# A change to a kernel

A Trainium2 kernel in raw Bass. Each change is traced through the code before it is run; then its result is given, and at the end why.

## The inputs

From the reference program:

~~~python
D_MODEL = 1024
BATCH = 1
SEQ = 256
DEPTH = 2
GRID_W = 64
SSM_WIDTH = D_MODEL
SSM_GROUP = 16
SSM_GROUPS = SSM_WIDTH // SSM_GROUP
SSM_STATE = 64
SSM_DIRS = 2
LOG_STEP_MIN = math.log(1e-3)
LOG_STEP_MAX = math.log(1e-1)
N_HEADS = 16
N_KV_HEADS = 4
HEAD_DIM = D_MODEL // N_HEADS
Q_PER_KV = N_HEADS // N_KV_HEADS
ROPE_AXIS_DIM = HEAD_DIM // 2
ROPE_THETA = 10000.0
ATTN_BLOCK = 128
QKV_WIDTH = (N_HEADS + 2 * N_KV_HEADS) * HEAD_DIM
D_FF = ((8 * D_MODEL // 3 + 127) // 128) * 128
N_EXPERTS = 8
TOP_K = 2
D_FF_EXPERT = 7 * D_MODEL // 2
N_EVEN = (DEPTH + 1) // 2
N_ODD = DEPTH // 2
NORM_EPS = 1e-6
kernel_name = "hybrid_s5_axial_gqa_moe_encoder"
~~~

The reference program's inputs, by name, type and shape:

~~~text
x: float32 [1, 256, 1024]
norm_gains: float32 [2, 4, 1024]
ssm_w_in: float32 [1, 1024, 1024]
ssm_lambda_re: float32 [1, 2, 64, 64]
ssm_lambda_im: float32 [1, 2, 64, 64]
ssm_log_step: float32 [1, 2, 64]
ssm_b_re: float32 [1, 2, 64, 64, 16]
ssm_b_im: float32 [1, 2, 64, 64, 16]
ssm_c_re: float32 [1, 2, 64, 16, 64]
ssm_c_im: float32 [1, 2, 64, 16, 64]
ssm_d: float32 [1, 1024]
ssm_w_glu: float32 [1, 1024, 1024]
ssm_w_out: float32 [1, 1024, 1024]
ffn_w_gate: float32 [1, 1024, 2816]
ffn_w_up: float32 [1, 1024, 2816]
ffn_w_down: float32 [1, 2816, 1024]
attn_w_qkv: float32 [1, 1024, 1536]
attn_q_gain: float32 [1, 64]
attn_k_gain: float32 [1, 64]
attn_w_out: float32 [1, 1024, 1024]
moe_w_router: float32 [1, 1024, 8]
moe_w_gate: float32 [1, 8, 1024, 3584]
moe_w_up: float32 [1, 8, 1024, 3584]
moe_w_down: float32 [1, 8, 3584, 1024]
~~~

## The kernel

This version passes the check below. Parts that the changes do not touch are left out, as marked.

~~~python
import concourse.bass as bass
from concourse import mybir
from contextlib import ExitStack
WIDE = (144, 256)
def hybrid_trunk(nc, x_in, norm_gains, ssm_w_in, ssm_lambda_re, ssm_lambda_im, ssm_log_step,
                 ssm_b_re, ssm_b_im, ssm_c_re, ssm_c_im, ssm_d, ssm_w_glu, ssm_w_out,
                 ffn_w_gate, ffn_w_up, ffn_w_down, attn_w_qkv, attn_q_gain, attn_k_gain,
                 attn_w_out, moe_w_router, moe_w_gate, moe_w_up, moe_w_down,
                 rope_cos, rope_sin, out, stop=99):
    f32, i32 = mybir.dt.float32, mybir.dt.int32
    ALU, ACT, AX = mybir.AluOpType, mybir.ActivationFunctionType, mybir.AxisListType
    MUL, ADD, SUB = ALU.mult, ALU.add, ALU.subtract
    P = 128
    SEQ, D = x_in.shape[1], x_in.shape[2]
    NT, KD = SEQ // P, D // P
    DIRS, GROUPS, ST = ssm_lambda_re.shape[1:]
    GC = D // GROUPS
    CH = P // GC
    NC = SEQ // CH
    GP = GROUPS // 2
    DG = DIRS * GP
    NPOW = CH + 1
    SB = 4
    NB = DG // SB
    EPS = 1e-6
    IW = 256
    ITEM = KD * IW
    SLOTS = 21
    FF_STEPS = ffn_w_gate.shape[2] // IW
    EXP, EFF = moe_w_gate.shape[1], moe_w_gate.shape[3]
    EX_STEPS = EFF // IW
# ... lines 32 to 37 left out
    assert HALF * 3 == SLOTS and EX_STEPS == 2 * HALF and CH * GC == P and NC * CH == SEQ
    ctx = ExitStack()
    with ctx:
# ... lines 41 to 43 left out
        def sg(name):
            if name not in sems:
                sems[name] = ctx.enter_context(nc.semaphore(name))
            return sems[name]
# ... lines 48 to 52 left out
        k_scr = nc.dram_tensor("k_scr", (GROUPS, GC, 15 * GC), f32, kind="Internal").ap()
        def at(off, *shape):
            n = 1
            for s in shape:
                n *= s
            assert off + n <= BIGW
            v = big[:, off:off + n]
            if len(shape) == 1:
                return v
            names = "abcd"[:len(shape)]
            return v.rearrange(f"p ({' '.join(names)}) -> p {' '.join(names)}",
                               **{names[i]: shape[i] for i in range(len(shape) - 1)})
# ... lines 65 to 74 left out
        def slot(n):
            return at((n % SLOTS) * ITEM, KD, IW)
        def slot_down(n):
            return at((n % SLOTS) * ITEM, 2, D)
        RA, RDS, RC, REZ, RB = 0, 8192, 20480, 28672, 36864
        X_, HT, N1, R8_ = 45056, 47104, 49152, 51200
        x = at(X_, NT, D)
        hT = at(HT, KD, SEQ)
        nat = at(N1, NT, D)
        nat_flat = at(N1, NT * D)
        post_gain = at(R8_, D)
        w_in = at(RA, 4, KD, IW)
        xbd = at(RA, 2, DG, 2, NC)
        u_grp = at(RA, GROUPS, CH, GC)
        u_tok = at(RB, CH, D)
        w_glu = at(RB, 4, KD, IW)
        w_out0 = at(REZ, 4, KD, IW)
        bbar = at(RDS, 2, DG + 1, GC)
        cP = at(RDS + 2080, 2, DG, GC)
        S_ = at(RDS + 4128, 2, DG, NC)
        bP = at(RDS + 4128, 2, DG, GC)
        pw = at(RDS + 8224, 2, NPOW, DG)
        pd = at(RDS + 9376, 2, NPOW, DG)
        def tmp(n):
            assert n < 27
            return at(RDS + 10528 + 64 * n, DG)
        yg = at(RDS + 4128, GROUPS, NC)
        gT = at(RDS + 4128 + 2048, KD, SEQ)
        mT = hT
        wt = [at(RC + 1024 * i, 2, SB, P) for i in range(2)]
        wm = [at(RC + 2048 + 1024 * i, SB, 2, P) for i in range(2)]
# ... lines 106 to 116 stand in the diff
        raw_g = at(REZ + 512, P)
        raw_s = at(REZ + 640, 2)
        raw_d = at(REZ + 704, GC)
# ... lines 120 to 129 stand in the diff
        kT = at(46080, NKV, SEQ)
        qT = hT
        k_dup = at(N1, NT, NKV, 2, HD)
        rope_m = [at(HT + 512 * i, NH, HD // 2) for i in range(4)]
        o_nat = qkv
        prob = [at(N1 + 512 * i, 2, SEQ) for i in range(2)]
        probT = [at(N1 + 1024 + 512 * i, 2, NT, P) for i in range(2)]
        rope_raw = at(52224, 2, NT, HD // 2)
        qk_gain = at(52352, 2, HD)
        rope_t = at(N1 + 1280, 2, 4, NT, HD // 2)
# ... lines 140 to 170 left out
        last_gain = at(((3 * FF_STEPS + QKV // IW + D // IW + EXP * 3 * EX_STEPS) % SLOTS) * ITEM, D)
# ... lines 172 to 175 left out
        w_in_v = [w[0].rearrange("(k p) n -> p k n", p=P) for w in (ssm_w_in, ssm_w_glu, ssm_w_out)]
        def cols(w, j):
            return w.rearrange("(k p) n -> p k n", p=P)[:, :, j * IW:(j + 1) * IW]
        def rows(w, j):
            return w[j * IW:(j + 1) * IW, :].rearrange("(f p) n -> p f n", p=P)
# ... lines 181 to 184 left out
        items += [cols(attn_w_qkv[0], j) for j in range(QKV // IW)]
        ITEM_WO = len(items)
        items += [cols(attn_w_out[0], j) for j in range(D // IW)]
# ... lines 188 to 199 left out
        def _(sp):
# ... lines 201 to 203 left out
            for i in range(2):
                sp.dma_start(raw_l[0:DG, i, :], lam_v[i]).then_inc(sg("lam_in"), 16)
            sp.dma_start(raw_s[0:DG, :], ssm_log_step[0].rearrange("d (g a) -> (d g) a", a=2)).then_inc(sg("lam_in"), 16)
            sp.dma_start(raw_g[0:64, :], norm_gains.rearrange("l n (k p) -> (l n k) p", p=P)).then_inc(sg("gain_in"), 16)
            sp.dma_start(raw_d[0:GROUPS, :], ssm_d[0].rearrange("(g s) -> g s", s=GC)).then_inc(sg("gain_in"), 16)
            for i, w in enumerate((ssm_b_re, ssm_b_im)):
                sp.dma_start(raw_b[0:DG, i, :, :], w[0].rearrange("d (g a) p s -> (d g) (a p) s", a=2)).then_inc(sg("b_in"), 16)
            for i, w in enumerate((ssm_c_re, ssm_c_im)):
                for a in range(2):
                    sp.dma_start(raw_c[0:DG, i, :, a * ST:(a + 1) * ST],
                                 w[0].rearrange("d (g a) s p -> a (d g) s p", a=2)[a]).then_inc(sg("c_in"), 16)
            for i in range(4):
                sp.dma_start(w_in[:, i, :, :], w_in_v[0][:, :, i * IW:(i + 1) * IW]).then_inc(sg(f"mix_w{i}"), 16)
            for t in range(NT):
                sp.wait_ge(sg("u_act"), t + 1)
                sp.wait_ge(sg("u_dve"), t + 1)
# ... lines 220 to 226 stand in the diff
            for j in range(SB):
                for a in range(2):
                    sp.dma_start(k_w[j, a], kall[32 * j:32 * j + GC, a, :, :, :].rearrange("p q t o -> p q (t o)")).then_inc(sg("k_stored"), 16)
            sp.wait_ge(sg("k_stored"), 16 * 2 * SB)
            sp.wait_ge(sg("y_state"), NB)
# ... lines 232 to 237 stand in the diff
            if stop <= 1:
                return
            for n, src in enumerate(items[:33] if stop == 2 else items):
                if n == 4:
                    sp.wait_ge(sg("m_ready"), 8)
                if n == 10:
                    sp.wait_ge(sg("gT_tr"), 4)
                if n == 14:
                    sp.wait_ge(sg("out0_done"), 1)
# ... lines 247 to 250 left out
                if n == SLOTS - 1:
                    sp.wait_ge(sg("x_done"), 2)
                    sp.dma_start(post_gain[:, :], norm_gains[0, 3:4, :].to_broadcast([P, D])).then_inc(sg("post_gain_in"), 16)
                    for i, w in enumerate((rope_cos, rope_sin)):
                        sp.dma_start(rope_raw[:, i], w.rearrange("(t p) f -> p t f", p=P)).then_inc(sg("rope_in"), 16)
                    for i, w in enumerate((attn_q_gain, attn_k_gain)):
                        sp.dma_start(qk_gain[:, i], w[0:1, :].to_broadcast([P, HD])).then_inc(sg("rope_in"), 16)
            if stop <= 2:
                return
            def moe_item(e, m):
                j, kind = divmod(m, 3)
                js = slice(j * IW, (j + 1) * IW)
# ... lines 263 to 275 left out
            sp.dma_start(post_gain[:, :], norm_gains[1, 1:2, :].to_broadcast([P, D])).then_inc(sg("post_gain_in"), 16)
# ... lines 277 to 290 left out
            sp.dma_start(post_gain[:, :], norm_gains[1, 2:3, :].to_broadcast([P, D])).then_inc(sg("post_gain_in"), 16)
# ... lines 292 to 300 left out
            sp.dma_start(last_gain[:, :], norm_gains[1, 3:4, :].to_broadcast([P, D])).then_inc(sg("last_gain_in"), 16)
# ... lines 302 to 309 left out
        def _(pool):
            step = [0]
            def link(ins):
                step[0] += 1
                ins.then_inc(sg("pool_step"), 1)
                pool.wait_ge(sg("pool_step"), step[0])
            link(pool.memset(ident[:, :], 0.0))
            pool.affine_select(out=ident[:, :], in_=ident[:, :], compare_op=ALU.not_equal, fill=1.0,
                               base=0, pattern=[[-1, P]], channel_multiplier=1).then_inc(sg("ident_ready"), 1)
            pool.memset(bbar[:, :, DG, :], 0.0).then_inc(sg("bbar_pad"), 1)
            link(pool.memset(nhalf[:, :], -0.5))
            def rstd_of(n):
                pool.wait_ge(sg("ms_ready"), n + 1)
                pool.tensor_tensor(rstd[:, :], msq[:, :], nhalf[:, 0:2], ALU.pow).then_inc(sg("rstd_ready"), 1)
            rstd_of(0)
            pool.wait_ge(sg("bbar_ready"), 1)
            for b in range(NB):
# ... lines 327 to 346 stand in the diff
            rstd_of(1)
            if stop <= 1:
                return
            rstd_of(2)
            rstd_of(3)
            if stop <= 2:
                return
            rstd_of(4)
# ... lines 355 to 378 left out
        def _(act):
            step = [0]
            def link(ins):
                step[0] += 1
                ins.then_inc(sg("act_step"), 1)
                act.wait_ge(sg("act_step"), step[0])
# ... lines 385 to 390 left out
            def sum_squares(sources):
                for t, src in enumerate(sources):
                    ins = act.activation(nat_sq(t, src), src, ACT.Square, accum_out=ssq[:, t:t + 1])
                    ins.then_inc(sg("ssq_ready"), 1)
            def hT_half(n, gain):
                for b in (0, 2):
                    act.wait_ge(sg("tr_ready"), 4 * n + b + 1)
                    for k in (2 * b, 2 * b + 1):
                        ins = act.activation(hT[:, k, :], ps[:, b, (k % 2) * SEQ:(k % 2 + 1) * SEQ], ACT.Copy,
                                             scale=1.0 if gain is None else gcol[:, gain * 8 + k:gain * 8 + k + 1])
                    ins.then_inc(sg("hT_ready"), 1)
# ... lines 402 to 405 left out
            act.activation(tmp(2), ps[:, 4, 128:192], ACT.Exp).then_inc(sg("step_ready"), 1)
            act.wait_ge(sg("ang_ready"), 1)
            act.activation(tmp(4), tmp(3), ACT.Exp).then_inc(sg("mag_ready"), 1)
            act.activation(tmp(7), tmp(5), ACT.Sin).then_inc(sg("mag_ready"), 1)
            act.activation(tmp(8), tmp(6), ACT.Sin).then_inc(sg("mag_ready"), 1)
            for i in range(2):
                act.wait_ge(sg("bc_tr"), 2 * i + 2)
                bank = 5 if i == 0 else 6
                for h in range(2):
                    act.activation(bP[:, i, :, 8 * h:8 * h + 8].rearrange("p g s -> p s g"),
                                   ps[:, 5 + h, :].rearrange("p (s g) -> p s g", g=DG), ACT.Copy).then_inc(sg("bc_out"), 1)
            for i in range(2):
                act.wait_ge(sg("bc_tr"), 4 + 2 * i + 2)
                for h in range(2):
                    act.activation(cP[:, i, :, 8 * h:8 * h + 8].rearrange("p g s -> p s g"),
                                   ps[:, 5 + h, :].rearrange("p (s g) -> p s g", g=DG), ACT.Copy).then_inc(sg("bc_out"), 1)
            act.wait_ge(sg("gain_tr"), 1)
            act.activation(gcol[:, :], ps[:, 7, 0:64], ACT.Copy).then_inc(sg("gcol_ready"), 1)
# ... lines 424 to 426 left out
            for k in range(NPOW):
                ins = act.activation(pd[:, :, k, :], pw[:, :, CH - k, :], ACT.Copy)
            ins.then_inc(sg("pd_ready"), 1)
            for t in range(NT):
                act.wait_ge(sg("u_mm"), t + 1)
                act.activation(nat[:, t, 0:512], ps[:, 2 * t, :], ACT.Copy).then_inc(sg("u_act"), 1)
            act.wait_ge(sg("u_tok_in"), 16 * NT * CH)
            GA = 28
            act.activation(u_grp[0:NC, 0:GA].rearrange("p g s i -> p s g i"),
                           u_tok[0:NC, :, 0:GA * GC].rearrange("p s (g i) -> p s g i", i=GC), ACT.Copy).then_inc(sg("u_grp_ready"), 1)
            for b in range(4):
                act.wait_ge(sg("uc_tr"), b + 1)
                act.activation(uc[:, 16 * b:16 * b + 16, :].rearrange("p g c -> p (g c)"), ps[:, b, :], ACT.Copy).then_inc(sg("uc_ready"), 1)
            for b in range(NB):
                if b >= 2:
                    act.wait_ge(sg("s_mm"), b - 1)
                for h in range(2):
                    act.wait_ge(sg("w_tr"), 2 * b + h + 1)
                    act.activation(wm[b % 2][:, 2 * h:2 * h + 2, :, :].rearrange("p g r q -> p (g r q)"),
                                   ps[:, 2 * (b % 2) + h, :], ACT.Copy).then_inc(sg("w_out_act"), 1)
                if b >= 1:
                    act.wait_ge(sg("s_mm"), b)
                    act.activation(S_[:, :, SB * (b - 1):SB * b, :].rearrange("p r g c -> p r (g c)"),
                                   ps[:, 4 + (b - 1) % 2, 0:256].rearrange("p (r x) -> p r x", r=2), ACT.Copy).then_inc(sg("s_out"), 1)
# ... lines 451 to 456 stand in the diff
                lo = CH - 1 if d == 0 else 0
                if d == 0:
                    ins = act.activation(kall[:, :, q, CH - 1:15, :],
                                         ps[:, 4 + 2 * (b % 2):6 + 2 * (b % 2), 0:P].rearrange("p a (t o) -> p a t o", o=GC), ACT.Copy)
                else:
                    ins = act.activation(kall[:, :, q, 0:CH - 1, :],
                                         ps[:, 4 + 2 * (b % 2):6 + 2 * (b % 2), 0:(CH - 1) * GC].rearrange("p a (t o) -> p a t o", o=GC), ACT.Copy)
                if d == 1:
# ... lines 465 to 470 stand in the diff
            for r in range(0, 16, 2):
                act.wait_ge(sg("g_tr"), r + 1)
                act.activation(g_tok[0:NC, :, 64 * r:64 * r + 64].rearrange("c t (g o) -> c g t o", o=GC),
                               ps[0:NC, 4 + r % 4, :].rearrange("c (g t o) -> c g t o", g=4, t=CH), ACT.Copy).then_inc(sg("g_tok_act"), 1)
            for b in (0, 2):
                act.wait_ge(sg("gT_tr"), b + 1)
                act.activation(gT[:, 2 * b:2 * b + 2, :].rearrange("p k (c t) -> p k t c", t=CH),
                               ps[:, b, :].rearrange("p (k t c) -> p k t c", k=2, t=CH), ACT.Copy).then_inc(sg("gT_ready"), 1)
# ... lines 479 to 498 left out
            act.wait_ge(sg("proj_done"), QKV // IW)
            act.wait_ge(sg("x_stored"), 16)
            act.activation(qkv[:, 0, :].rearrange("p (b n) -> p b n", b=3), ps[:, 0:3, :], ACT.Copy).then_inc(sg("qkv_act"), 1)
# ... lines 502 to 506 left out
            for b in (0, 2):
                act.wait_ge(sg("q_tr"), b + 1)
                act.activation(qT[:, 2 * b:2 * b + 2, :], ps[:, b, :].rearrange("p (k n) -> p k n", k=2), ACT.Copy).then_inc(sg("qT_ready"), 1)
            act.wait_ge(sg("k_tr"), 1)
            act.activation(kT[:, 0:2, :], ps[:, 4, :].rearrange("p (k n) -> p k n", k=2), ACT.Copy).then_inc(sg("qT_ready"), 1)
# ... lines 512 to 518 left out
            for b in (0, 2):
                act.wait_ge(sg("oT_tr"), b + 1)
                act.activation(hT[:, 2 * b:2 * b + 2, :], ps[:, b, :].rearrange("p (k n) -> p k n", k=2), ACT.Copy).then_inc(sg("hT_ready"), 1)
            act.wait_ge(sg("proj_done"), QKV // IW + D // IW)
# ... lines 523 to 530 left out
            def gathered(e, other, count):
                for b in (0, 2):
                    act.wait_ge(sg("gather_mm"), 4 * e + b + 1)
                    ins = act.activation(xg[:, 2 * b:2 * b + 2, :], ps[:, b, :].rearrange("p (k n) -> p k n", k=2), ACT.Copy)
                    if b == 2:
                        ins.then_inc(sg("xg_ready"), 2)
                    else:
                        ins.then_inc(sg(other), count)
            def selection_transposed(e):
                act.wait_ge(sg("selg_tr"), e + 1)
                act.activation(sel_gT.rearrange("p a b n -> p (a b n)"), ps[:, 6, :], ACT.Copy).then_inc(sg("selgT_ready"), 1)
            def expert_narrow(e):
                gathered(e, "yT_ready", 4)
                for s in range(EX_STEPS + 1):
# ... lines 545 to 549 left out
                    if s >= 1:
# ... lines 551 to 553 left out
                        act.activation(m_hidT[(s - 1) % 2], ps[:, 4 + (s - 1) % 2, 0:SEQ], ACT.Copy).then_inc(sg("hidT_ready"), 1)
# ... lines 555 to 557 left out
                act.activation(y_lo[:, 0:512], ps[:, 2, :], ACT.Copy).then_inc(sg("y_ready"), 2)
            def expert_wide(e):
# ... lines 560 to 568 left out
                for b in (0, 2):
                    act.activation(yT[:, 2 * b:2 * b + 2, :], ps[:, 2 + b, :].rearrange("p (k n) -> p k n", k=2), ACT.Copy).then_inc(sg("yT_ready"), 1)
                act.wait_ge(sg("y_tr"), 2 * e + 1)
                act.activation(y_lo[:, 0:512], ps[:, 6, :], ACT.Copy).then_inc(sg("y_ready"), 1)
                act.wait_ge(sg("y_tr"), 2 * e + 2)
                act.activation(y_hi[:, 0:512], ps[:, 0, :], ACT.Copy).then_inc(sg("y_ready"), 1)
# ... lines 575 to 586 left out
        def _(dve):
            step = [0]
            def link(ins):
                step[0] += 1
                ins.then_inc(sg("dve_step"), 1)
                dve.wait_ge(sg("dve_step"), step[0])
            def tt(o, a, b, op):
                link(dve.tensor_tensor(o, a, b, op))
            def mean_square(n):
                dve.wait_ge(sg("ssq_ready"), 2 * (n + 1))
                dve.tensor_scalar(msq[:, :], ssq[:, :], 1.0 / D, EPS, MUL, ADD).then_inc(sg("ms_ready"), 1)
# ... lines 598 to 602 left out
            def hT_half(n, gain):
                for b in (1, 3):
                    dve.wait_ge(sg("tr_ready"), 4 * n + b + 1)
                    for k in (2 * b, 2 * b + 1):
                        ins = dve.tensor_scalar(hT[:, k, :], ps[:, b, (k % 2) * SEQ:(k % 2 + 1) * SEQ],
                                                1.0 if gain is None else gcol[:, gain * 8 + k:gain * 8 + k + 1], None, MUL)
                    ins.then_inc(sg("hT_ready"), 1)
            def post_norm(n, bank):
# ... lines 611 to 613 left out
                for t in range(NT):
                    link(dve.scalar_tensor_tensor(nat[:, t, :], ps[:, bank + 2 * t:bank + 2 * t + 2, :].rearrange("p a b -> p (a b)"),
                                                  rstd[:, t:t + 1], post_gain[:, :], MUL, MUL))
                    dve.tensor_tensor(x[:, t, :], x[:, t, :], nat[:, t, :], ADD).then_inc(sg("x_done"), 1)
            dve.wait_ge(sg("lam_in"), 48)
            dve.tensor_copy(raw_l[0:DG, 2, :].rearrange("g (a p) -> g a p", a=2),
                            raw_s[0:DG, :].unsqueeze(2).to_broadcast([DG, 2, ST])).then_inc(sg("lstep_spread"), 1)
            pre_norm(0)
            dve.wait_ge(sg("gain_in"), 32)
            dve.tensor_copy(raw_dx[0:GROUPS, :, :], raw_d[0:GROUPS, :].unsqueeze(1).to_broadcast([GROUPS, CH, GC])).then_inc(sg("d_spread"), 1)
            lr, li, st, ea, mag, rs, rc_, sn, cs = (tmp(i) for i in range(9))
# ... lines 625 to 630 left out
            n_, t_ = tmp(9), tmp(10)
            MAGIC = 12582912.0
            link(dve.tensor_scalar(n_, rs, 0.15915494309189535, MAGIC, MUL, ADD))
            link(dve.tensor_scalar(n_, n_, -MAGIC, None, ADD))
            for c in (6.28125, 1.9350051879882812e-3, 3.019915981956753e-7):
                link(dve.scalar_tensor_tensor(rs, n_, -c, rs, MUL, ADD))
# ... lines 637 to 640 left out
            dve.tensor_scalar(rc_, t_, -1.0, 1.5707963267948966, MUL, ADD).then_inc(sg("ang_ready"), 1)
# ... lines 642 to 646 left out
            def cmul(o_re, o_im, a, b, shape, t1, t2):
                tt(t1, a[0], b[0], MUL)
                tt(t2, a[1], b[1], MUL)
                link(dve.tensor_tensor(o_re, t1, t2, SUB))
                tt(t1, a[0], b[1], MUL)
                tt(t2, a[1], b[0], MUL)
                link(dve.tensor_tensor(o_im, t1, t2, ADD))
            q1, q2 = tmp(11), tmp(12)
            cmul(pw[:, 0, 2, :], pw[:, 1, 2, :], (pw[:, 0, 1, :],) + (pw[:, 1, 1, :],), (pw[:, 0, 1, :], pw[:, 1, 1, :]), None, q1, q2)
            w1 = mtmp[0][:, 0:2 * DG].rearrange("p (k g) -> p k g", k=2)
            w2 = mtmp[1][:, 0:2 * DG].rearrange("p (k g) -> p k g", k=2)
            b2 = [pw[:, r, 2:3, :].to_broadcast([P, 2, DG]) for r in range(2)]
            cmul(pw[:, 0, 3:5, :], pw[:, 1, 3:5, :], (pw[:, 0, 1:3, :], pw[:, 1, 1:3, :]), b2, None, w1, w2)
            w1 = mtmp[0][:, 0:4 * DG].rearrange("p (k g) -> p k g", k=4)
            w2 = mtmp[1][:, 0:4 * DG].rearrange("p (k g) -> p k g", k=4)
            b4 = [pw[:, r, 4:5, :].to_broadcast([P, 4, DG]) for r in range(2)]
            cmul(pw[:, 0, 5:9, :], pw[:, 1, 5:9, :], (pw[:, 0, 1:5, :], pw[:, 1, 1:5, :]), b4, None, w1, w2)
            dve.memset(tmp(26), 0.0).then_inc(sg("pw_ready"), 1)
            den, nr, qr, qi = tmp(13), tmp(14), tmp(15), tmp(16)
            tt(q1, lr, lr, MUL)
            tt(q2, li, li, MUL)
            tt(den, q1, q2, ADD)
            link(dve.reciprocal(den, den))
            link(dve.tensor_scalar(nr, pw[:, 0, 1, :], -1.0, None, ADD))
            tt(q1, nr, lr, MUL)
            tt(q2, pw[:, 1, 1, :], li, MUL)
            tt(q1, q1, q2, ADD)
# ... lines 674 to 676 left out
            tt(q1, q1, q2, SUB)
            tt(qi, q1, den, MUL)
            dve.wait_ge(sg("bc_out"), 4)
            m1 = at(REZ + 4096, DG, GC)
            m2 = at(REZ + 4096 + 1024, DG, GC)
            qb = [v.unsqueeze(2).to_broadcast([P, DG, GC]) for v in (qr, qi)]
            tt(m1, bP[:, 0], qb[0], MUL)
            tt(m2, bP[:, 1], qb[1], MUL)
            tt(bbar[:, 0, 0:DG, :], m1, m2, SUB)
# ... lines 686 to 689 left out
            dve.tensor_tensor(bbar[:, 1, 0:DG, :], m1, m2, ADD).then_inc(sg("bbar_ready"), 1)
# ... lines 691 to 693 left out
            e1 = (tmp(17), tmp(18))
            cur = (cs, sn)
            for i in range(3):
                nxt = e1 if i % 2 == 0 else (tmp(19), tmp(20))
# ... lines 698 to 700 left out
                tt(q1, q1, q2, ADD)
                link(dve.tensor_scalar(q1, q1, -0.5, 1.5, MUL, ADD))
# ... lines 703 to 706 left out
            link(dve.tensor_copy(dcol[:, :], ps[:, 7, 64:128]))
            link(dve.memset(ec[:, 0, :, 0:1], 1.0))
            link(dve.memset(ec[:, 1, :, 0:1], 0.0))
            n = 1
            while n < NC:
                bb = [v.unsqueeze(2).to_broadcast([P, DG, n]) for v in cur]
                t1 = at(REZ + 4096, DG, n)
                t2 = at(REZ + 4096 + 1024, DG, n)
                cmul(ec[:, 0, :, n:2 * n], ec[:, 1, :, n:2 * n], (ec[:, 0, :, 0:n], ec[:, 1, :, 0:n]), bb, None, t1, t2)
                if 2 * n < NC:
                    nxt = (tmp(21), tmp(22)) if cur[0] is not None and n in (1, 4, 16) else (tmp(23), tmp(24))
# ... lines 718 to 723 left out
            def build_wt(b):
                d = b // (NB // 2)
                s = slice(SB * b, SB * (b + 1))
                pt = pd[:, :, 1:NPOW, s] if d == 0 else pw[:, :, 0:CH, s]
                v4 = [m[:, 0:SB * P].rearrange("p (g s i) -> p g s i", g=SB, s=CH) for m in mtmp]
                for i in range(2):
                    ins = dve.tensor_tensor(v4[i], bbar[:, i, s, :].unsqueeze(2).to_broadcast([P, SB, CH, GC]),
                                            pt[:, i].rearrange("p s g -> p g s").unsqueeze(3).to_broadcast([P, SB, CH, GC]), MUL)
                link(ins)
                if b >= 2:
# ... lines 734 to 740 stand in the diff
            GA = 28
            for s in range(CH):
                ins = dve.tensor_copy(u_grp[0:NC, GA:, s, :], u_tok[0:NC, s, GA * GC:].rearrange("p (g i) -> p g i", i=GC))
# ... lines 744 to 778 stand in the diff
                pt = pw[:, :, :, s] if d == 0 else pd[:, :, :, s]
                v4 = [m.rearrange("p (g s i) -> p g s i", g=SB, s=NPOW) for m in mtmp]
                for i in range(2):
                    ins = dve.tensor_tensor(v4[i], cP[:, i, s, :].unsqueeze(2).to_broadcast([P, SB, NPOW, GC]),
                                            pt[:, i].rearrange("p s g -> p g s").unsqueeze(3).to_broadcast([P, SB, NPOW, GC]), MUL)
                link(ins)
                if b >= 2:
                    dve.wait_ge(sg("y_state"), b - 1)
# ... lines 787 to 795 stand in the diff
                dve.tensor_tensor(yg[:, 16 * b:16 * b + 16, :].rearrange("p g c -> p (g c)"), ps[:, b, :],
                                  ud[:, 16 * b:16 * b + 16, :].rearrange("p g c -> p (g c)"), ADD).then_inc(sg("y_sum"), 1)
            for r in range(1, 16, 2):
                dve.wait_ge(sg("g_tr"), r + 1)
                dve.tensor_copy(g_tok[0:NC, :, 64 * r:64 * r + 64].rearrange("c t (g o) -> c g t o", o=GC),
                                ps[0:NC, 4 + r % 4, :].rearrange("c (g t o) -> c g t o", g=4, t=CH)).then_inc(sg("g_tok_dve"), 1)
            for b in (1, 3):
                dve.wait_ge(sg("gT_tr"), b + 1)
                dve.tensor_copy(gT[:, 2 * b:2 * b + 2, :].rearrange("p k (c t) -> p k t c", t=CH),
# ... lines 805 to 825 left out
            dve.wait_ge(sg("proj_done"), QKV // IW)
# ... lines 827 to 829 left out
            for w in range(2):
                for i, (cs_, par) in enumerate(((0, 0), (1, 1), (1, 0), (0, 1))):
                    ins = dve.tensor_tensor(rope_t[:, w, i], rope_raw[:, cs_],
                                            qk_gain[:, w, par::2].unsqueeze(1).to_broadcast([P, NT, HD // 2]), MUL)
            link(ins)
            for t in range(NT):
                dve.wait_ge(sg("head_sq"), t + 1)
                dve.tensor_reduce(hms[:, t * QK:(t + 1) * QK], nat_flat[:, 0:QK * HD].rearrange("p (h d) -> p h d", d=HD), AX.X, ADD).then_inc(sg("head_sum"), 1)
            dve.wait_ge(sg("head_sum"), NT)
            dve.tensor_scalar(hms[:, 0:NT * QK], hms[:, 0:NT * QK], 1.0 / HD, EPS, MUL, ADD).then_inc(sg("head_ms"), 1)
# ... lines 840 to 842 left out
            def finish_heads(q):
# ... lines 844 to 847 left out
                dve.tensor_tensor(o_nat[:, t, h0 * 512:(h0 + 1) * 512].rearrange("p (h d) -> p h d", d=HD),
                                  ps[:, 6 + q % 2, :].rearrange("p (h d) -> p h d", d=HD),
                                  prcp[:, 8 * q:8 * q + 8].unsqueeze(2).to_broadcast([P, 8, HD]), MUL).then_inc(sg("o_ready"), 1)
            for t in range(NT):
                v = qkv[:, t, 0:QK * HD].rearrange("p (h d) -> p h d", d=HD)
                tt(v, v, hrs[:, t * QK:(t + 1) * QK].unsqueeze(2).to_broadcast([P, QK, HD]), MUL)
                for w in range(2):
                    hs = slice(0, NH) if w == 0 else slice(NH, QK)
                    nh = NH if w == 0 else NKV
                    for i in range(4):
                        ins = dve.tensor_tensor(rope_m[i][:, 0:nh], v[:, hs, (i % 2)::2],
                                                rope_t[:, w, i, t].unsqueeze(1).to_broadcast([P, nh, HD // 2]), MUL)
                    link(ins)
                    if w == 0:
                        dve.tensor_tensor(v[:, hs, 0::2], rope_m[0], rope_m[1], SUB)
                        link(dve.tensor_tensor(v[:, hs, 1::2], rope_m[2], rope_m[3], ADD))
                    else:
                        for c in range(2):
                            dve.tensor_tensor(k_dup[:, t, :, c, 0::2], rope_m[0][:, 0:nh], rope_m[1][:, 0:nh], SUB)
                            ins = dve.tensor_tensor(k_dup[:, t, :, c, 1::2], rope_m[2][:, 0:nh], rope_m[3][:, 0:nh], ADD)
                        ins.then_inc(sg("rope_done"), 1)
# ... lines 869 to 907 left out
            dve.tensor_tensor(lshift, logit, lmax.unsqueeze(2).to_broadcast([P, NT, EXP]), SUB).then_inc(sg("logits_shifted"), 1)
            lj = logit.unsqueeze(2).to_broadcast([P, NT, EXP, EXP])
            li_ = logit.unsqueeze(3).to_broadcast([P, NT, EXP, EXP])
            dve.tensor_tensor(gt_, lj, li_, ALU.is_gt)
            tt(eq_, lj, li_, ALU.is_equal)
            tt(eq_, eq_, lower_e.unsqueeze(1).to_broadcast([P, NT, EXP, EXP]), MUL)
            tt(gt_, gt_, eq_, ADD)
            link(dve.tensor_reduce(beats, gt_, AX.X, ADD))
# ... lines 916 to 919 left out
            link(dve.tensor_reduce(wsum, wexp, AX.X, ADD))
            link(dve.reciprocal(wsum, wsum))
            tt(gate[:, :, 0:EXP], wexp, wsum.unsqueeze(2).to_broadcast([P, NT, EXP]), MUL)
# ... lines 923 to 935 left out
            def add_scattered(e):
                for q in range(4):
# ... lines 938 to 941 left out
                    dve.tensor_tensor(av, av, ps[:, 4 + q, :].rearrange("p (t n) -> p t n", t=NT), ADD).then_inc(sg("acc_done"), 1)
            def expert_narrow(e, T):
                M = P // T
                gathered(e)
                for s in range(EX_STEPS):
# ... lines 947 to 950 left out
                    if s == 0:
                        dve.wait_ge(sg("acc_done"), 4 * e + 1)
                        for t in range(NT):
                            dve.tensor_scalar(sel_g[:, t, 0:P].rearrange("p (r m) -> p r m", r=T),
                                              iota[:, 0:M].unsqueeze(1).to_broadcast([P, T, M]),
# ... lines 956 to 996 left out
            for t in range(NT):
                link(dve.scalar_tensor_tensor(acc[:, t, :], acc[:, t, :], rstd[:, t:t + 1], last_gain[:, :], MUL, MUL))
                dve.tensor_tensor(acc[:, t, :], acc[:, t, :], nat[:, t, :], ADD).then_inc(sg("y_final"), 1)
        @block.tensor
        def _(pe):
# ... lines 1002 to 1013 left out
            for i in range(3):
                m = pe.transpose(ps[:, 4, 64 * i:64 * i + 64], raw_l[0:DG, i, :], id64)
# ... lines 1016 to 1018 left out
            for r in range(4):
                if r >= 1:
                    pe.wait_ge(sg("bc_out"), 2 * r)
                for h in range(2):
                    for s in range(8):
                        src = raw_b[0:DG, r, :, 8 * h + s] if r < 2 else raw_c[0:DG, r - 2, 8 * h + s, :]
# ... lines 1025 to 1030 left out
            pe.transpose(ps[:, 7, 64:128], raw_dx[0:GROUPS, :, :].rearrange("g t o -> g (t o)"), id64).then_inc(sg("d_tr"), 1)
            transposed_nat(0)
            pe.wait_ge(sg("hT_ready"), 4)
            for t in range(NT):
                for i in range(4):
                    if t == 0:
                        pe.wait_ge(sg(f"mix_w{i}"), 16)
                    for k in range(KD):
                        m = pe.matmul(ps[:, 2 * t + i // 2, (i % 2) * IW:(i % 2 + 1) * IW], hT[:, k, t * P:(t + 1) * P],
# ... lines 1040 to 1044 left out
            for b in range(4):
                for g in range(16 * b, 16 * b + 16):
                    m = pe.transpose(ps[:, b, (g % 16) * NC:(g % 16 + 1) * NC],
                                     u_grp[0:NC, g, :, :].rearrange("c s i -> c (s i)"), ident[0:NC, 0:NC])
                m.then_inc(sg("uc_tr"), 1)
            def w_transposes(b):
                pe.wait_ge(sg("wt_ready"), b + 1)
# ... lines 1052 to 1055 left out
                for g in range(SB):
                    for r in range(2):
                        n = 2 * g + r
                        m = pe.transpose(ps[:, 2 * (b % 2) + n // 4, (n % 4) * P:(n % 4 + 1) * P], wt[b % 2][:, r, g, :], ident[:, :])
                    if g % 2 == 1:
                        m.then_inc(sg("w_tr"), 1)
            def s_matmuls(b):
                pe.wait_ge(sg("w_out_act"), 2 * (b + 1))
                if b >= 2:
                    pe.wait_ge(sg("s_out"), b - 1)
                d = b // (NB // 2)
                for g in range(SB):
                    gp = (SB * b + g) % GP
                    for a in range(2):
                        rhs = uc[:, 2 * gp + a, :] if d == 0 else uc[:, 2 * gp + a, ::-1]
                        for r in range(2):
                            m = pe.matmul(ps[64 * a:64 * a + 64, 4 + b % 2, r * P + g * NC:r * P + (g + 1) * NC],
                                          wm[b % 2][:, g, r, 64 * a:64 * a + 64], rhs, start=True, stop=True)
                m.then_inc(sg("s_mm"), 1)
            for b in range(NB):
                w_transposes(b)
                if b >= 1:
# ... lines 1078 to 1084 stand in the diff
                v = vv[b % 2]
# ... lines 1086 to 1101 stand in the diff
                    for r in range(2):
                        rhs = xbd[:, r, dg, :, :] if d == 0 else xbd[:, r, dg, :, ::-1]
                        m = pe.matmul(ps[:, gp // 8, (gp % 8) * 64:(gp % 8 + 1) * 64],
                                      v[:, r, g, y0:y0 + CH, :].rearrange("p t o -> p (t o)"), rhs,
                                      start=(d == 0 and gp % 8 == 0 and r == 0), stop=False, skip_group_check=True)
                m.then_inc(sg("y_state"), 1)
            pe.wait_ge(sg("toe_in"), 16 * CH)
            for g in range(GROUPS):
                m = pe.matmul(ps[:, g // 16, (g % 16) * NC:(g % 16 + 1) * NC], toe[:, g, :], uc[:, g, :],
# ... lines 1111 to 1113 left out
            for r in range(16):
# ... lines 1115 to 1117 left out
                for g in range(4 * r, 4 * r + 4):
                    m = pe.transpose(ps[0:NC, 4 + r % 4, (g % 4) * P:(g % 4 + 1) * P], yg[:, g, :], ident[:, :])
                m.then_inc(sg("g_tr"), 1)
            pe.wait_ge(sg("g_tok_act"), 8)
            pe.wait_ge(sg("g_tok_dve"), 8)
            for b in range(4):
                for k in (2 * b, 2 * b + 1):
                    for t in range(CH):
                        m = pe.transpose(ps[:, b, (k % 2) * SEQ + t * NC:(k % 2) * SEQ + (t + 1) * NC],
                                         g_tok[0:NC, t, k * P:(k + 1) * P], ident[0:NC, 0:NC])
                m.then_inc(sg("gT_tr"), 1)
            pe.wait_ge(sg("gT_ready"), 4)
            for m_ in range(KD):
                if m_ % 2 == 0:
                    pe.wait_ge(sg(f"mix_w{m_ // 2}"), 32)
                if m_ >= 4:
                    pe.wait_ge(sg("m_ready"), m_ - 3)
                for k in range(KD):
                    m = pe.matmul(ps[:, 4 + m_ % 4, 0:SEQ], w_glu[:, m_ // 2, k, (m_ % 2) * P:(m_ % 2 + 1) * P],
                                  gT[:, k, :], start=k == 0, stop=k == KD - 1)
                m.then_inc(sg("glu_mm"), 1)
            pe.wait_ge(sg("m_ready"), 8)
            for t in range(NT):
                for i in range(4):
                    if t == 0:
                        pe.wait_ge(sg(f"mix_w{i}"), 48)
                    for k in range(KD):
                        m = pe.matmul(ps[:, 2 * t + i // 2, (i % 2) * IW:(i % 2 + 1) * IW], mT[:, k, t * P:(t + 1) * P],
                                      w_out0[:, i, k, :], start=k == 0, stop=k == KD - 1)
            m.then_inc(sg("out0_done"), 1)
            if stop <= 1:
                return
            transposed_nat(1)
            pe.wait_ge(sg("hT_ready"), 8)
            def ffn_down(c):
                n = 3 * (c // 2) + 2
                pe.wait_ge(*item_full(n))
                pe.wait_ge(sg("hid_ready"), c + 1)
# ... lines 1156 to 1177 left out
            for i in range(QKV // IW):
                pe.wait_ge(*item_full(ITEM_QKV + i))
                for t in range(NT):
                    for k in range(KD):
                        m = pe.matmul(ps[:, 3 * t + i // 2, (i % 2) * IW:(i % 2 + 1) * IW], hT[:, k, t * P:(t + 1) * P],
# ... lines 1183 to 1240 left out
            for i in range(D // IW):
                pe.wait_ge(*item_full(ITEM_WO + i))
                for t in range(NT):
                    for k in range(KD):
                        m = pe.matmul(ps[:, 4 + 2 * t + i // 2, (i % 2) * IW:(i % 2 + 1) * IW], hT[:, k, t * P:(t + 1) * P],
# ... lines 1246 to 1274 left out
            def expert_narrow(e, T):
                M, w = P // T, IW // T
# ... lines 1277 to 1427 left out
~~~

## The check

Each version is built for the chip and then run in the instruction-level simulator with its race detector on. The run must end, and the outputs must be finite and agree with the reference within bounds. A version can fail by a data race, a semaphore race, a deadlock, NaN or inf, wrong values, a read of memory that it has not written, or a refusal by the build. The simulator fills memory that was never written with NaN and refuses most reads of bytes that still belong to an earlier tile.

## Change 1, to the kernel above

~~~diff
--- before.py
+++ after.py
@@ -106,11 +106,12 @@
         kall = at(RC, 2, 8, 15, GC)
         kzero = at(RC + 3840, 2, 8, GC)
         mtmp = [at(RC + 5800 + 576 * i, SB * NPOW * GC) for i in range(4)]
+        ptmp = [mtmp[2:4], [at(RC + 4100 + 576 * i, SB * NPOW * GC) for i in range(2)]]
         toe = at(RC, GROUPS, P)
         g_tok = at(RC, CH, D)
         ec = at(REZ, 2, DG, NC)
         zz = at(REZ + 4096, 2, DG, NC)
-        vv = [at(REZ + 4096 + 1152 * i, 2, SB, NPOW, GC) for i in range(2)]
+        vv = [at(i, 2, SB, NPOW, GC) for i in (N1 + 1024, RB + 3 * ITEM)]
         raw_b = at(RB, 2, P, GC)
         raw_c = at(RB + 4096, 2, GC, P)
         raw_l = at(REZ, 4, P)
@@ -120,10 +121,10 @@
         raw_dx = at(REZ + 768, CH, GC)
         uc = at(HT, GROUPS, NC)
         ud = at(N1, GROUPS, NC)
-        tmp8 = at(N1, DG, NC)
-        r8t = at(R8_, GP, NC)
+        tmp8 = at(N1, GP, NC)
+        r8t = at(N1 + 1024 + 1152, GP, NC)
         sig = at(N1, KD, SEQ)
-        dcol = at(52224, GROUPS)
+        dcol = at(52352, GROUPS)
         sil = [at(43008 + 256 * i, SEQ) for i in range(2)]
         hid = [at(43520 + 256 * i, SEQ) for i in range(2)]
         qkv = at(43008, NT, QKV)
@@ -220,7 +221,7 @@
                 for s in range(CH):
                     sp.dma_start(u_tok[16 * t:16 * t + 16, s, :], nat[s:P:CH, t, :]).then_inc(sg("u_tok_in"), 16)
             sp.wait_ge(sg("u_grp_ready"), 2)
-            for i in range(4):
+            for i in range(3):
                 sp.dma_start(w_glu[:, i, :, :], w_in_v[1][:, :, i * IW:(i + 1) * IW]).then_inc(sg(f"mix_w{i}"), 16)
             sp.wait_ge(sg("k_final"), 1)
             k_w = k_scr.rearrange("(q j a) s x -> j a s q x", j=SB, a=2)
@@ -232,6 +233,7 @@
             for s in range(CH):
                 sp.dma_start(toe[GC * s:GC * (s + 1), :, :],
                              k_scr.rearrange("g s x -> s g x")[:, :, (CH - 1 - s) * GC:(CH - 1 - s) * GC + P]).then_inc(sg("toe_in"), 16)
+            sp.dma_start(w_glu[:, 3, :, :], w_in_v[1][:, :, 3 * IW:4 * IW]).then_inc(sg("mix_w3"), 16)
             for i in range(4):
                 sp.dma_start(w_out0[:, i, :, :], w_in_v[2][:, :, i * IW:(i + 1) * IW]).then_inc(sg(f"mix_w{i}"), 16)
             sp.dma_start(post_gain[:, :], norm_gains[0, 1:2, :].to_broadcast([P, D])).then_inc(sg("post_gain_in"), 16)
@@ -327,20 +329,25 @@
                 d, q = divmod(b, NB // 2)
                 s = slice(SB * b, SB * (b + 1))
                 pt = pd[:, :, 1:NPOW, s] if d == 0 else pw[:, :, 0:CH, s]
-                if b >= 1:
-                    pool.wait_ge(sg("wt_ready"), b)
+                if b >= 2:
+                    pool.wait_ge(sg("wt_ready"), b - 1)
                 for i, (bi, ti) in enumerate(((0, 1), (1, 0))):
-                    pool.tensor_tensor(mtmp[2 + i][:, 0:SB * P].rearrange("p (g s i) -> p g s i", g=SB, s=CH),
+                    pool.tensor_tensor(ptmp[b % 2][i][:, 0:SB * P].rearrange("p (g s i) -> p g s i", g=SB, s=CH),
                                        bbar[:, bi, s, :].unsqueeze(2).to_broadcast([P, SB, CH, GC]),
                                        pt[:, ti].rearrange("p s g -> p g s").unsqueeze(3).to_broadcast([P, SB, CH, GC]),
                                        MUL).then_inc(sg("wt_pool"), 1)
+                if b >= NB - 8:
+                    if b == NB - 8:
+                        pool.wait_ge(sg("uc_tr"), 4)
+                    z = b - (NB - 8)
+                    pool.memset(xbd.rearrange("p r g a c -> p (r g a c)")[:, z * 1024:(z + 1) * 1024], 0.0).then_inc(sg("xbd_zero"), 1)
             for b in range(NB):
                 d, q = divmod(b, NB // 2)
                 s = slice(SB * b, SB * (b + 1))
                 pt = pw[:, :, :, s] if d == 0 else pd[:, :, :, s]
-                pool.wait_ge(sg("wt_ready"), NB) if b == 0 else pool.wait_ge(sg("v_ready"), b)
+                pool.wait_ge(sg("wt_ready"), NB - 1 + b) if b < 2 else pool.wait_ge(sg("v_ready"), b - 1)
                 for i, (ci, ti) in enumerate(((0, 1), (1, 0))):
-                    pool.tensor_tensor(mtmp[2 + i].rearrange("p (g s i) -> p g s i", g=SB, s=NPOW),
+                    pool.tensor_tensor(ptmp[b % 2][i].rearrange("p (g s i) -> p g s i", g=SB, s=NPOW),
                                        cP[:, ci, s, :].unsqueeze(2).to_broadcast([P, SB, NPOW, GC]),
                                        pt[:, ti].rearrange("p s g -> p g s").unsqueeze(3).to_broadcast([P, SB, NPOW, GC]),
                                        MUL).then_inc(sg("v_pool"), 1)
@@ -451,6 +458,15 @@
             act.wait_ge(sg("s_mm"), NB)
             act.activation(S_[:, :, SB * (NB - 1):SB * NB, :].rearrange("p r g c -> p r (g c)"),
                            ps[:, 4 + (NB - 1) % 2, 0:256].rearrange("p (r x) -> p r x", r=2), ACT.Copy).then_inc(sg("s_out"), 1)
+            def states_placed(d):
+                g = slice(GP * d, GP * (d + 1))
+                for r in range(2):
+                    act.wait_ge(sg("x_nat"), 2 * d + r + 1)
+                    for a in range(2):
+                        h = slice(64 * a, 64 * a + 64)
+                        act.activation(xbd[h, r, g, a, 1:NC], zz[h, r, g, 0:NC - 1], ACT.Copy).then_inc(sg("x_ready"), 1)
+            act.wait_ge(sg("xbd_zero"), 8)
+            states_placed(0)
             for b in range(NB):
                 d, q = divmod(b, NB // 2)
                 act.wait_ge(sg("k_mm"), b + 1)
@@ -465,6 +481,8 @@
                     ins = act.activation(kzero[:, :, q, :],
                                          ps[:, 4 + 2 * (b % 2):6 + 2 * (b % 2), (CH - 1) * GC:CH * GC], ACT.Copy)
                 ins.then_inc(sg("k_out"), 1)
+                if b == NB // 2 - 1:
+                    states_placed(1)
             for b in range(4):
                 act.wait_ge(sg("y_sum"), b + 1)
                 act.activation(yg[:, 16 * b:16 * b + 16, :], yg[:, 16 * b:16 * b + 16, :], ACT.Gelu_apprx_tanh).then_inc(sg("gelu"), 1)
@@ -734,7 +752,7 @@
                     dve.wait_ge(sg("w_tr"), 2 * (b - 1))
                 link(dve.tensor_tensor(wt[b % 2][:, 0].rearrange("p g x -> p (g x)"), mtmp[0][:, 0:SB * P], mtmp[1][:, 0:SB * P], SUB))
                 dve.wait_ge(sg("wt_pool"), 2 * (b + 1))
-                dve.tensor_tensor(wt[b % 2][:, 1].rearrange("p g x -> p (g x)"), mtmp[2][:, 0:SB * P], mtmp[3][:, 0:SB * P], ADD).then_inc(sg("wt_ready"), 1)
+                dve.tensor_tensor(wt[b % 2][:, 1].rearrange("p g x -> p (g x)"), ptmp[b % 2][0][:, 0:SB * P], ptmp[b % 2][1][:, 0:SB * P], ADD).then_inc(sg("wt_ready"), 1)
             build_wt(0)
             build_wt(1)
             dve.wait_ge(sg("u_tok_in"), 16 * NT * CH)
@@ -744,35 +762,42 @@
             ins.then_inc(sg("u_grp_ready"), 1)
             for b in range(2, NB):
                 build_wt(b)
-            dve.wait_ge(sg("uc_tr"), 4)
-            link(dve.memset(xbd[:, :, :, :, :], 0.0))
             m2_, m4_, m8_ = tmp(21), tmp(22), tmp(25)
             tt(m2_, mag, mag, MUL)
             tt(m4_, m2_, m2_, MUL)
             tt(m8_, m4_, m4_, MUL)
-            dve.wait_ge(sg("s_out"), NB)
-            tt(zz[:, 0], S_[:, 0], ec[:, 0], MUL)
-            tt(tmp8, S_[:, 1], ec[:, 1], MUL)
-            tt(zz[:, 0], zz[:, 0], tmp8, ADD)
-            tt(zz[:, 1], S_[:, 1], ec[:, 0], MUL)
-            tt(tmp8, S_[:, 0], ec[:, 1], MUL)
-            tt(zz[:, 1], zz[:, 1], tmp8, SUB)
-            for d in range(DIRS):
-                gsl = slice(GP * d, GP * (d + 1))
-                link(dve.tensor_copy(r8t[:, :, :], m8_[:, gsl].unsqueeze(2).to_broadcast([P, GP, NC])))
-                link(dve.memset(r8t[:, :, 0:1], 0.0))
-                for r in range(2):
-                    ins = dve.tensor_tensor_scan(S_[:, r, gsl, :].rearrange("p g c -> p (g c)"), r8t[:, :, :].rearrange("p g c -> p (g c)"),
-                                                 zz[:, r, gsl, :].rearrange("p g c -> p (g c)"), 0.0, MUL, ADD)
-                link(ins)
-            for r, (ea_, eb_, op) in enumerate(((0, 1, SUB), (1, 0, ADD))):
-                tt(zz[:, 0], S_[:, 0], ec[:, ea_], MUL)
-                tt(tmp8, S_[:, 1], ec[:, eb_], MUL)
-                for a in range(2):
-                    h = slice(64 * a, 64 * a + 64)
-                    ins = dve.tensor_tensor(xbd[h, r, :, a, 1:NC], zz[h, 0, :, 0:NC - 1], tmp8[h, :, 0:NC - 1], op)
-                link(ins)
-            dve.memset(tmp(26), 0.0).then_inc(sg("x_ready"), 1)
+            def chunk_scan(d, step):
+                g = slice(GP * d, GP * (d + 1))
+                z0, z1, t8 = zz[:, 0, g], zz[:, 1, g], tmp8[:, :]
+                s0, s1, c0, c1 = S_[:, 0, g], S_[:, 1, g], ec[:, 0, g], ec[:, 1, g]
+                if step == 0:
+                    dve.wait_ge(sg("s_out"), NB // 2 * (d + 1))
+                    dve.tensor_tensor(z0, s0, c0, MUL)
+                    tt(t8, s1, c1, MUL)
+                    tt(z0, z0, t8, ADD)
+                elif step == 1:
+                    dve.tensor_tensor(z1, s1, c0, MUL)
+                    tt(t8, s0, c1, MUL)
+                    tt(z1, z1, t8, SUB)
+                elif step == 2:
+                    link(dve.tensor_copy(r8t[:, :, :], m8_[:, g].unsqueeze(2).to_broadcast([P, GP, NC])))
+                    link(dve.memset(r8t[:, :, 0:1], 0.0))
+                elif step < 5:
+                    r = step - 3
+                    link(dve.tensor_tensor_scan(S_[:, r, g, :].rearrange("p g c -> p (g c)"), r8t[:, :, :].rearrange("p g c -> p (g c)"),
+                                                zz[:, r, g, :].rearrange("p g c -> p (g c)"), 0.0, MUL, ADD))
+                elif step == 5:
+                    dve.tensor_tensor(z0, s0, c0, MUL)
+                    tt(t8, s1, c1, MUL)
+                elif step == 6:
+                    dve.tensor_tensor(z0, z0, t8, SUB).then_inc(sg("x_nat"), 1)
+                    dve.wait_ge(sg("x_nat"), 2 * d + 1)
+                    dve.tensor_tensor(z1, s1, c0, MUL)
+                    tt(t8, s0, c1, MUL)
+                else:
+                    dve.tensor_tensor(z1, z1, t8, ADD).then_inc(sg("x_nat"), 1)
+            for step_ in range(8):
+                chunk_scan(0, step_)
             for b in range(NB):
                 d = b // (NB // 2)
                 s = slice(SB * b, SB * (b + 1))
@@ -787,9 +812,12 @@
                 v = vv[b % 2]
                 link(dve.tensor_tensor(v[:, 0].rearrange("p g s i -> p (g s i)"), mtmp[0], mtmp[1], SUB))
                 dve.wait_ge(sg("v_pool"), 2 * (b + 1))
-                dve.scalar_tensor_tensor(v[:, 1].rearrange("p g s i -> p (g s i)"), mtmp[2], -1.0, mtmp[3], MUL, SUB).then_inc(sg("v_ready"), 1)
+                dve.scalar_tensor_tensor(v[:, 1].rearrange("p g s i -> p (g s i)"), ptmp[b % 2][0], -1.0, ptmp[b % 2][1], MUL, SUB).then_inc(sg("v_ready"), 1)
+                if b < 8:
+                    chunk_scan(1, b)
             dve.wait_ge(sg("k_out"), NB)
             dve.tensor_tensor(kall[:, :, :, CH - 1, :], kall[:, :, :, CH - 1, :], kzero[:, :, :, :], ADD).then_inc(sg("k_final"), 1)
+            dve.wait_ge(sg("y_state"), NB)
             tt(ud[:, :, :], uc[:, :, :], dcol[:, :].unsqueeze(2).to_broadcast([P, GROUPS, NC]), MUL)
             for b in range(4):
                 dve.wait_ge(sg("y_mm"), b + 1)
@@ -1078,7 +1106,6 @@
                     s_matmuls(b - 1)
             s_matmuls(NB - 1)
             pe.wait_ge(sg("s_out"), NB)
-            pe.wait_ge(sg("x_ready"), 1)
             for b in range(NB):
                 d = b // (NB // 2)
                 pe.wait_ge(sg("v_ready"), b + 1)
@@ -1086,16 +1113,17 @@
                 if b >= 2:
                     pe.wait_ge(sg("k_out"), b - 1)
                 k0 = 0 if d == 0 else 1
-                for a in range(2):
+                for r in range(2):
                     for g in range(SB):
                         dg = SB * b + g
-                        for r in range(2):
+                        for a in range(2):
                             m = pe.matmul(ps[32 * g:32 * g + 32, 4 + 2 * (b % 2) + a, 0:P],
                                           bbar[64 * a:64 * a + 64, r, dg:dg + 2, :].rearrange("p g i -> p (g i)"),
                                           v[64 * a:64 * a + 64, r, g, k0:k0 + CH, :].rearrange("p t o -> p (t o)"),
                                           start=r == 0, stop=r == 1)
                 m.then_inc(sg("k_mm"), 1)
                 y0 = 1 if d == 0 else 0
+                pe.wait_ge(sg("x_ready"), 4 * (d + 1))
                 for g in range(SB):
                     dg = SB * b + g
                     gp = dg % GP
~~~

### Trace

1. The hunks, in order.
   - Layout: `ptmp` pairs `mtmp[2:4]` with new space at RC+4100. `vv` moves to N1+1024 and RB+3*ITEM. `tmp8` halves, `r8t` moves to N1+2176, `dcol` moves to 52352.
   - SP: `w_glu` 3 is loaded after the `toe` loads, on `mix_w3`.
   - Pool: waits become one trip looser over two `ptmp` pairs. `xbd` is zeroed in 8 pieces on `xbd_zero`.
   - ACT: `states_placed(d)` copies `zz` to `xbd`, between `x_nat` and `x_ready`.
   - DVE: the scan is split by direction. Direction 1 is spread over v trips 0 to 7, and a `y_state` wait is added before `ud`.
   - PE: the k matmuls run r outermost. The `x_ready` wait moves into the b loop.

2. Addresses in fp32 words. Sizes: DG=64, GP=32, NC=32, SB=4, NPOW=9, NB=16.
   - `vv[0]` is 50176 to 51328 (1152 words). `r8t` is 51328 to 52352, `dcol` 52352 to 52416, `tmp8` 49152 to 50176. These four are disjoint.
   - `qk_gain` already reaches 52480, so `dcol` fits. Its DMA comes only after `x_done`, long after `ud` reads `dcol`.
   - `vv[1]` is 43008 to 44160, inside `w_glu` part 3 and inside `u_tok`.
   - `ptmp[1]` is RC+4100 to RC+5252. `kzero` ends at RC+4096, `wm` at RC+4096, and `mtmp` starts at RC+5800. There is no overlap until `toe`.

3. Can an older user of these bytes still be active?
   - `nat` and `u_tok`: DVE waits `u_tok_in`. ACT's read of `u_tok` feeds `uc_tr`, which precedes every `s_out`, and DVE waits `s_out` before the first v write.
   - `ud` covers 49152 to 51200, hence part of `vv[0]`. The added `dve.wait_ge(sg("y_state"), NB)` retires PE's reads of it.
   - `post_gain` (51200 to 52224), `toe`, `w_glu` part 3 and `w_out0` (over `ec` and `zz`) are loaded after SP's `y_state` NB wait. That implies `v_ready` 16 and `x_ready` 8, so the scans and ACT's copies are done.

4. Pool against DVE, two pairs deep.
   - In the wt loop, trip 2 waits `wt_ready` 1, so build 0 has read pair 0. Trip 15 waits 14, so build 13 has read pair 1.
   - In the v loop, trip 0 waits 15 (build 14, pair 0) and trip 1 waits 16 (build 15, pair 1). Trip 2 waits `v_ready` 1 and trip 15 waits 14.
   - DVE waits `wt_pool` or `v_pool` at 2*(b+1), and Pool alone increments each. Running ahead does no harm.

5. Is the zeroing of `xbd` ordered? `xbd` fills 0 to 8192, which is `u_grp`.
   - Pool waits `uc_tr` 4 at trip 8, after the transposes read `u_grp`. Those need `u_grp_ready` 2, of which ACT gives one and DVE gives the other between builds 1 and 2, so no cycle forms.
   - Pieces z=0 to 7 of 1024 words cover all 8192. ACT waits `xbd_zero` 8 and PE follows through `x_ready`.

6. Direction 0 of the scan.
   - `s_out` 8 covers blocks 0 to 7, g 0 to 31. ACT goes on writing g 32 and up in `S_`, which is strided but disjoint.
   - Step 0 issues the z0 product without a link, then a linked t8. The link's increment belongs to a later instruction on the same strict FIFO queue, and other linked pairs here (`gt_`, `eq_`) are built that way.
   - Step 6 increments `x_nat` to 1 and waits for it before t8 is overwritten. Step 7 makes it 2.
   - The old output was S0·c0 − S1·c1 and S0·c1 + S1·c0. The new z0 and z1 are the same, and ACT shifts them by one chunk per 64-partition half. Column 0 and the opposite halves stay zero. The values agree.

7. Direction 1 and a possible cycle.
   - Trip 0 waits `s_out` 16, which PE also needs and which depends on nothing later. Steps 6 and 7 in trips 6 and 7 raise `x_nat` to 3 and 4.
   - DVE trip 7 needs `y_state` 6, from PE trip 5. That needs `v_ready` 6, `k_out` 4 and `x_ready` 4.
   - ACT calls `states_placed(1)` after `k_out` 8, which needs k_mm 8 and so v 7. DVE then issues step 7, ACT raises `x_ready` to 8, and PE trip 8 proceeds. Meanwhile DVE trip 8 needs `y_state` 7, which PE has given. No loop remains.
   - `x_ready` gains 2 per r, 4 per direction, matching `4 * (d + 1)`.

8. k matmuls with r outermost. Does a later start clear an open partial?
   - Output (g, a) sits in quadrant g of bank 4+2*(b%2)+a, giving eight distinct bank and quadrant pairs. The Trainium skill's PSUM page says the clear covers the bank over the written quadrants only, and groups in different quadrants are independent.
   - Row half a owns its own bank, so two row tiles never write one bank.
   - Each r=1 matmul finds its own bits set and adds.
   - Whether the group check objects to open groups in different quadrants is not decided by a printed line. By the hardware rule there is no conflict.

9. `mix_w3`. `w_glu` part 3 takes it from 16 to 32, and `w_out0` part 3, issued shortly after with no wait between, to 48. Can `mix_w3` at 32 be met by mixed increments?
   - The skill's DMA page warns that two DMAs in flight on one semaphore can fill each other's count, so the exposure is real on silicon.
   - The earlier order also had no wait on `mix_w` between the two loads. The intervening waits on `k_final`, `k_stored` and `y_state` say nothing about `w_glu`, though they did give it far more time.
   - Here five transfers separate the two starts, counting part 3 itself and three earlier `w_out0` loads, on one issuing engine. PE reaches this wait only after the Toeplitz, gelu and transpose work.
   - The formal relation is unchanged and the window is narrower, so this stays a residual risk.

10. Operands. ACT copies start at partition 0 or 64 on both sides. Pool's memset is SBUF only. The scan operands are 1024 elements each.

11. Weighing. No certain fault appears. The placements, the counts and the chain across ACT, DVE, PE and Pool all close. The riskiest new access is `vv[1]` under `w_glu` part 3, closed by `sp.wait_ge(sg("y_state"), NB)`. What remains is the shared `mix_w3` count and the group check on interleaved quadrants. The forecast is a pass.

Verdict before the run: it passes the check (chance of passing: 77 in 100).

### Result

The version failed with a semaphore race.

~~~text
SemaphoreRace: PE (I-4660) waits for semaphore $109 mix_w3 >= 32, which can be met by SP (I-112) (incremented it to 32) and also by SP (I-116) (incremented it to 48): on hardware the wait may pass after either.
~~~

## Trying a fix

Step 9 found this: I-112 is the moved w_glu part 3 load (to 32), I-116 the w_out0 part 3 load (to 48), and PE I-4660 wants 32. SP must wait for mix_w3 at 32 before the later load; other mix_w pairs keep their order.

~~~diff
--- before.py
+++ after.py
@@ -235,4 +235,5 @@
                              k_scr.rearrange("g s x -> s g x")[:, :, (CH - 1 - s) * GC:(CH - 1 - s) * GC + P]).then_inc(sg("toe_in"), 16)
             sp.dma_start(w_glu[:, 3, :, :], w_in_v[1][:, :, 3 * IW:4 * IW]).then_inc(sg("mix_w3"), 16)
+            sp.wait_ge(sg("mix_w3"), 32)
             for i in range(4):
                 sp.dma_start(w_out0[:, i, :, :], w_in_v[2][:, :, i * IW:(i + 1) * IW]).then_inc(sg(f"mix_w{i}"), 16)
~~~

The increment to 48 is now issued only after the increments to 16 and 32 have landed, so PE's wait for 32 has one meaning. SP's own wait cannot be met by the later load. The awaited transfer is already issued and depends on nothing later, so no deadlock forms. The remaining risk is a second fault in the moved buffers or the split scan, where the recount of step 3 found none. Chance of passing: 88 in 100.

The patched version passed the check.

The pass confirms that ordering the load behind `mix_w3` at 32 closes the race; the patched version was not run on a chip. The patch cures the fault, and no printed part of the change is undone. It adds more order than needed: the `w_out0` loads 0 to 2 and the `post_gain` load also queue behind the wait. A wait just before the i = 3 load would hold back fewer.

## Why change 1 failed

By the Trainium skill's DMA page, two DMAs in flight on one semaphore can fill each other's count, so on a chip PE could read part 3 before it has all landed. Before the change, the `k_stored` wait likely protected the pair: those stores followed the load, and each engine's semaphore write lands after its earlier writes. The unmoved loads on `mix_w0` to `mix_w2` still have that wait.

The trace in hindsight. Step 9 asked the right question and quoted the right page, then let it go. It held that the earlier waits "say nothing about `w_glu`" and that "The formal relation is unchanged". Only the absence of a direct wait on `mix_w` was checked. The printed SP order shows the difference: the `k_stored` wait stood after the old load and stands before the new one, and the `y_state` wait is also passed before the load. The distance to PE's wait was then weighed as lowering the risk, though it does not order the two increments. "The window is narrower" is false as well: the two loads now start closer together, and the step itself says that the earlier order gave the first load far more time.

Its count was wrong too. It wrote "five transfers separate the two starts, counting part 3 itself and three earlier `w_out0` loads", but those make four.

Step 11 listed the pair as what remains and still forecast a pass. Its other doubt, the group check on interleaved quadrants, did not come true: the patched version keeps that order of the k matmuls and passes.

To carry over. When a DMA load is moved past a wait, list the next DMA that increments the same semaphore and, if a consumer waits for the first one's count without the next one's, check that some wait between the two starts implies that the first has landed or that the consumer's wait for it has passed. A late consumer does not order the two increments.
